# A change to a kernel

A Trainium2 kernel in Tile. Each change is traced through the code before it is run; then its result is given, and at the end why.

## The inputs

From the reference program:

~~~python
D_MODEL = 1024
BATCH = 1
SEQ = 256
DEPTH = 2
DEC_BATCH = 8
DEC_SEQ = 1
PAST_LEN = 256
PAGE_SIZE = 128
HEAD_DIM = 64
MIX_WIDTH = D_MODEL
A_HEADS = (MIX_WIDTH // 2) // HEAD_DIM
A_WIDTH = A_HEADS * HEAD_DIM
B_WIDTH = MIX_WIDTH - A_WIDTH
B_GROUPS = 4
B_GROUP_DIM = B_WIDTH // B_GROUPS
CHUNK = 128
MOBA_BLOCK = 256
MOBA_TOPK = 3
ROPE_THETA = 500000.0
ROPE_DIMS = HEAD_DIM // 4
C_HEADS = (MIX_WIDTH // 2) // HEAD_DIM
C_WIDTH = C_HEADS * HEAD_DIM
D_WIDTH = MIX_WIDTH - C_WIDTH
POOL_WINDOWS = (2, 4, 8, 16)
POOL_GROUPS = len(POOL_WINDOWS)
POOL_GROUP_DIM = D_WIDTH // POOL_GROUPS
POOL_STATE = max(POOL_WINDOWS) - 1
Q_BLOCK = 128
D_FF = ((8 * D_MODEL // 3 + 255) // 256) * 256
CONV_W = 3
EPS = 1e-6
kernel_name = "moba_gmlp_stickbreaking_pool_convffn_step"
~~~

The reference program's inputs, by name, type and shape:

~~~text
x_prompt: float32 [1, 256, 1024]
x_sample: float32 [8, 1, 1024]
cache_l0_kv: float32 [20, 128, 2, 8, 64]
cache_l1_kv: float32 [20, 128, 2, 8, 64]
page_table: int32 [8, 2]
state_l1_pool: float32 [8, 15, 512]
state_ffn_conv: float32 [2, 8, 2, 2816]
l0_norm: float32 [1024]
l0_w_in: float32 [1024, 2560]
l0_sgu_gain: float32 [512]
l0_sgu_w: float32 [4, 128, 128]
l0_sgu_b: float32 [4, 128]
l0_w_out: float32 [1024, 1024]
l1_norm: float32 [1024]
l1_w_in: float32 [1024, 2048]
l1_pool_w: float32 [4, 128, 128]
l1_pool_scale: float32 [512]
l1_w_out: float32 [1024, 1024]
ffn_norm: float32 [2, 1024]
ffn_w_gate: float32 [2, 1024, 2816]
ffn_w_up: float32 [2, 1024, 2816]
ffn_conv_w: float32 [2, 3, 2816]
ffn_conv_b: float32 [2, 2816]
ffn_w_down: float32 [2, 2816, 1024]
final_norm: float32 [1024]
~~~

## The kernel

This version passes the check below. Parts that the changes do not touch are left out, as marked.

~~~python
from contextlib import ExitStack
import numpy as np
import concourse.bass as bass
import concourse.tile as tile
from concourse import mybir
from concourse._compat import with_exitstack
F32 = mybir.dt.float32
F32R = mybir.dt.float32r
BF16 = mybir.dt.bfloat16
I32 = mybir.dt.int32
AF = mybir.ActivationFunctionType
ALU = mybir.AluOpType
AX = mybir.AxisListType
PSUM = bass.MemoryType.PSUM
P = 128
D = 1024
KD = D // P
SEQ = 256
NS = 8
T = SEQ + NS
HD = 64
NH = 8
PAST = 256
PAGE = 128
NPG = PAST // PAGE
NPHYS = 20
SPE = 2
DFF = 2816
NF = DFF // P
EPS = 1e-6
MMB = 4
KQ = 5
WARM = 18
TW = 272
TF = 80
TG = ((0, TF), (TF, T))
YD = ((0, 0, 4, 4), (0, 4, 8, 8), (1, 2, 4, 4), (1, 0, 2, 0), (1, 4, 6, 6), (1, 6, 8, 7))
NEG = -1e30
SCALE = HD ** -0.5
POOLW = (2, 4, 8, 16)
NST = 15
def _split_order(ms, ks, group):
    half = len(ks) // 2
    out = []
    head, rest = ms[:group], ms[group:]
    for part in (ks[:half], ks[half:]):
        for m in head:
            out += [(m, k) for k in part]
    for m in rest:
        out += [(m, k) for k in ks]
    return out
OPEN = (KD - 2) * NF + 14
def _phases():
# ... lines 54 to 63 left out
    ph = []
    for l, ins in enumerate((in0, in1)):
        ph.append((f"in{l}", _split_order(ins, k8, 4) if l else q0 + [(m, k) for m in in0[4:] for k in k8]))
        ph.append((f"out{l}", _split_order(m8, kb, 4)))
        ph.append((f"ff{l}", _split_order(ff, k8, 4)))
        dn = [(m, k) for m in m8 for k in kd[m[1] % 2]]
        if l:
            dn.insert(OPEN, dn.pop((KD - 1) * NF))
        ph.append((f"dn{l}", dn))
    return ph
_PHASES = _phases()
_NB = sum(len(o) for _, o in _PHASES)
AHEAD = _NB - KD * NF + OPEN
C8 = 6
_CHUNKS = [8] * C8 + [16] * ((_NB - 8 * C8) // 16)
assert sum(_CHUNKS) == _NB
_COLS = {"in0": {"q": 0, "k": 4, "v": 8, "bu": 12, "bv": 16}, "in1": {"q": 0, "k": 4, "v": 8, "u": 12}}
def _pack_weights(w_in0, w_out0, w_in1, w_out1, gate, up, down):
    def blocks(w):
        kt, mt = w.shape[0] // P, w.shape[1] // P
        return w.reshape(kt, P, mt, P).transpose(2, 0, 1, 3).reshape(mt * kt, P, P), kt
# ... lines 85 to 104 left out
    out, o = [], 0
    for c in _CHUNKS:
        out.append(allb[np.array(idx[o:o + c])].transpose(1, 0, 2).reshape(-1))
        o += c
    return out
_FIRST = [((0, 2), (0, 1)), ((2, 4), (1, 1)), ((4, 8), (1, 2)), ((8, 12), (2, 3)), ((12, 16), (3, 4)), ((0, 0), (4, 5)), ((0, 0), (5, 8))]
def _first_cols(i):
    (b, e), (m, n) = _FIRST[i]
    return (KD if i == 0 else 0), (e - b) * P, (n - m) * T
def _pack_first(gain, x, chunks):
    w = np.concatenate([c.reshape(P, -1) for c in chunks[:2]], 1)
    rows = []
    for i, ((b, e), (m, n)) in enumerate(_FIRST):
        rows.append(np.concatenate(([gain] if i == 0 else []) + [w[:, b * P:e * P], x[:, m:n].reshape(P, -1)], 1).reshape(-1))
    return np.concatenate(rows)
_VEC = {}
def _vec_layout():
    o = 0
    for n, w in (("n1", 8), ("f0", 8), ("f1", 8), ("fin", 8), ("sg", 4), ("ps", 4),
                 ("cw", 2 * 3 * NF), ("cb", 2 * NF), ("w00", 4), ("b00", 4)):
        _VEC[n] = (o, w)
        o += w
    return o
_NVEC = _vec_layout()
_CST = {}
def _consts():
    f = np.float32
    parts = []
    def add(name, a):
        full = np.zeros((P, a.shape[1]), f)
        full[: a.shape[0]] = a
        _CST[name] = (sum(x.shape[1] for x in parts), a.shape[1])
        parts.append(full)
# ... lines 138 to 142 left out
    C, S = np.ones((P, T), f), np.zeros((P, T), f)
# ... lines 144 to 148 left out
    _EDGE = np.zeros((P, 384), f)
    _EDGE[r[1:], r[1:]], _EDGE[r, 2 * P + r] = 1, 1
    _ROPE = np.ascontiguousarray(np.concatenate([C, S], 1))
# ... lines 152 to 158 left out
    add("icnt", np.concatenate([np.tile((f(1) / np.minimum(np.arange(16) + 1, w).astype(f))[None, :], (P, 1)) for w in POOLW], 1))
    return np.ascontiguousarray(np.concatenate(parts, 1))
_CST_ARR = _consts()
_INS = [
    ("w", ((_NB - 16) * P * P,)), ("xw", (P * (KD + 16 * P + KD * T),)), ("x", (P, KD * T)), ("vec", (P, _NVEC)), ("cst", _CST_ARR.shape), ("rope", (P, 2 * T)), ("edge", (P, 384)),
    ("kt0", (NPHYS, P, 512)), ("vp0", (NPHYS, P, 512)), ("vt0", (NPHYS, P, 512)), ("kt1", (NPHYS, P, 512)), ("vp1", (NPHYS, P, 512)), ("vt1", (NPHYS, P, 512)),
    ("cstate", (P, 2 * NF * 2 * NS)), ("pstate", (P, 4 * NS * 16)),
    ("sguw", (P, 512)), ("sgub", (P, 512)), ("poolw", (P, 512)),
]
_OUTS = [
    ("y", (P * KD * T,)), ("k0", (P, 4, T)), ("v0", (P, 4, T)), ("bvn", (P, 4, NS)),
    ("k1", (P, 4, T)), ("v1", (P, 4, T)), ("poolp", (P, 4, NST)), ("pools", (P, 4, NS, 16)),
    ("cv0", (P, NF, 10)), ("cv1", (P, NF, 10)), ("cs0", (P, NF, NS)), ("cs1", (P, NF, NS)),
]
@with_exitstack
def tile_decoder_step(ctx: ExitStack, tc: tile.TileContext, a):
# ... lines 175 to 179 left out
        def keep(i):
            return tc.keep_in_program_order(i) if fixed[0] else i
        def matmul(self, *x, **k):
            return self.keep(nc.tensor.matmul(*x, **k))
        def transpose(self, *x, **k):
            return self.keep(nc.tensor.transpose(*x, **k))
    pe = TensorE()
    con = ctx.enter_context(tc.tile_pool(name="con", bufs=1))
    rawp = ctx.enter_context(tc.tile_pool(name="rawp", bufs=3))
    wsp = ctx.enter_context(tc.tile_pool(name="wsp", bufs=4))
    up = ctx.enter_context(tc.tile_pool(name="up", bufs=27))
    pp = ctx.enter_context(tc.tile_pool(name="pp", bufs=6))
    sm = ctx.enter_context(tc.tile_pool(name="sm", bufs=3))
    drp = ctx.enter_context(tc.tile_pool(name="drp", bufs=1, space=bass.MemoryType.DRAM))
    psm = ctx.enter_context(tc.tile_pool(name="psm", bufs=MMB, space=PSUM))
    psa = ctx.enter_context(tc.tile_pool(name="psa", bufs=8 - MMB, space=PSUM))
    def f4(name, shape=(P, 4, T), dt=F32):
        return up.tile(list(shape), dt, tag="u", name=name)
    def mv(name):
        return [f4(f"{name}_{x}", (P, 4, TW), F32R) for x in "hl"]
    def hl(tiles, k):
        return tiles[k // 4][0][:, k % 4, :T], tiles[k // 4][1][:, k % 4, :T]
    def at(name):
        return psa.tile([P, 512], F32, tag="at", name=name)
    X = con.tile([P, KD, T], F32, name="X")
    VEC = con.tile([P, _NVEC], F32, name="VEC")
    CST = con.tile([P, _CST_ARR.shape[1]], F32, name="CST")
    PT = con.tile([1, NS * NPG], I32, name="PT")
    con.tile([P, 24], F32, name="room")
    CSTATE = con.tile([P, 2, 2, NF, NS], F32, name="CSTATE")
    C0 = con.tile([P, 2, NF, NS], F32, name="C0")
    PALL = con.tile([P, 4, NS, 16], F32, name="PALL")
    def mmb(name):
        return psm.tile([P, 512], F32, tag="mm", name=name)
    def vec(n):
        o, w = _VEC[n]
        return VEC[:, o:o + w]
    def cst(n):
        o, w = _CST[n]
        return CST[:, o:o + w]
    chunk_of, off = {}, 0
    coff = []
    for ci, c in enumerate(_CHUNKS):
        coff.append(off)
        for t in range(off // 8, (off + c) // 8):
            chunk_of[t] = ci
        off += c
    NT = _NB // 8
    raws, splits = {}, {}
    issued = [None]
    def late(dst, src):
        issued[0] = tc.keep_in_program_order(nc.sync.dma_start(dst, src))
    def behind(i, j):
        tc.add_manual_dep(i.ins, j.ins.name, mybir.DependencyInfo(mybir.DependencyClass.NoSync, mybir.DependencyReason.DATA), reason="order")
    def wtiles(tt):
        return [wsp.tile([P, 8 * P], F32R, tag=f"w{x}", name=f"w{x}{tt}") for x in "hl"]
    def raw(ci):
        if ci not in raws:
            n = _CHUNKS[ci] * P
            r = f4(f"raw{ci}", (P, n)) if ci < C8 else rawp.tile([P, n], F32, tag="raw", name=f"raw{ci}")
            o = (coff[ci] - 16) * P * P
            raws[ci] = r
            src = a["w"][o:o + P * n].rearrange("(p f) -> p f", p=P)
            for e in range(0, n, n // 2 if ci == 2 else n):
                d = slice(e, e + (n // 2 if ci == 2 else n))
                late(r[:, d], src[:, d])
        return raws[ci]
    LOOK, ahead = 3, {}
    pos = [0]
    def split(t):
        for tt in range(len(splits), min(t + (2 if t in (3, 20, 21, 108) else LOOK), NT - 1) + 1):
            ci = chunk_of[tt]
            for c in range(ci, min(ci + 3, len(_CHUNKS))):
                raw(c)
            o = (tt * 8 - coff[ci]) * P
            src = raws[ci][:, o:o + 8 * P]
            h, l = splits[tt] = wtiles(tt)
            for i, j in zip((s.activation(h, src, AF.Copy), v.tensor_tensor(l, src, h.bitcast(F32), ALU.subtract)), ahead.pop(tt, ())):
                behind(i, j)
        return splits[t]
    spare = (32, 40)
    four = []
    inner = {}
    opened = {}
    def within(i, j):
        for f in inner.pop((i, j), ()):
            f()
    def run(order, rhs, evac, hooks=None):
        hooks = sorted((hooks or {}).items())
        n = 0
        seen, left, ps = {}, {}, {}
        for m, k in order:
            left[m] = left.get(m, 0) + 1
        for m, k in order:
            i = pos[0]
            pos[0] += 1
            h, l = split(i // 8)
            c = (i % 8) * P
            if m not in ps:
                ps[m] = opened[m] = at(f"mm{i}") if i in spare else psm.tile([P, 512], F32, tag="mm", name=f"mm{i}")
                first = True
            else:
                first = False
            left[m] -= 1
            o = ps[m][:, :T]
            xh, xl = rhs(m, k)
            free = i >= AHEAD and m == ("o", KD - 1)
            pe.matmul(o, h[:, c:c + P], xh, start=first, stop=False, skip_group_check=free)
            if i < 4 * KD:
                four.append((o, h[:, c:c + P], l[:, c:c + P], xh, xl, m if left[m] == 0 else None))
                if len(four) == 4:
                    if i == 3:
                        turns = ((2, 0), (2, 1), (4, 0), (4, 1), (4, 2), (4, 3), (2, 2), (2, 3))
                    else:
                        turns = [(x, f) for x in ((4, 2) if i // 4 in (KQ - 1, KQ + 1, KQ + 2) else (2, 4)) for f in range(4)]
                    for j, (x, f) in enumerate(turns):
                        b, wh, wl, xh, xl, d = four[f]
                        pe.matmul(b, wl if x == 2 else wh, xh if x == 2 else xl, start=False, stop=d is not None and j > 3)
                    for b, _, _, _, _, d in four:
                        if d is not None:
                            evac(d, b)
                    four.clear()
            else:
                within(i, 0)
                pe.matmul(o, h[:, c:c + P], xl, start=False, stop=False, skip_group_check=free)
                within(i, 1)
                pe.matmul(o, l[:, c:c + P], xh, start=False, stop=left[m] == 0, skip_group_check=free)
                if left[m] == 0:
                    evac(m, o)
            n += 1
            while hooks and n >= round(8 * (hooks[0][0] + 1)):
                for f in hooks.pop(0)[1]:
                    f()
    orders = dict(_PHASES)
    regs = []
    def page_regs(n):
        i = len(regs)
        loads, vals = nc.values_load_multi_w_load_instructions(PT[0:1, i:i + n], [mybir.EngineType.SP], min_val=0, max_val=NPHYS - 1)
        for x in loads:
            behind(x, issued[0])
        regs.extend(vals)
    CS = f4("ropecs", (P, 2, T))
    first, o = [], 0
    for i in range(len(_FIRST)):
        g_, w_, x_ = _first_cols(i)
        n = g_ + w_ + x_
# ... lines 326 to 334 left out
    page_regs(2)
    late(CS, a["rope"].rearrange("p (c t) -> p c t", c=2))
    page_regs(2)
    raw(6)
    page_regs(2)
    late(CST, a["cst"])
    page_regs(2)
    raw(7)
    page_regs(2)
    late(VEC, a["vec"])
    page_regs(6)
    GAIN = first[0][0]
# ... lines 347 to 353 left out
    ones = con.tile([P, P], F32, name="ones")
    v.memset(ones, 1.0)
    onesr = con.tile([P, P], F32R, name="onesr")
    g.tensor_copy(onesr, ones)
    epst = con.tile([P, 1], F32, name="epst")
    v.memset(epst, EPS)
    def operand_tile(dst, m, src, gain, pin=False):
        h, l = dst[0][:, m % 4, :T], dst[1][:, m % 4, :T]
        i = s.activation(h, src, AF.Copy, scale=gain)
        j = v.scalar_tensor_tensor(l, src, gain, h.bitcast(F32), ALU.mult, ALU.subtract)
        if pin:
            tc.keep_in_program_order(i)
            tc.keep_in_program_order(j)
    class Norm:
        def __init__(self, name, two=False):
            self.name, self.two, self.last = name, two, []
            self.acc = None
            self.seeded = False
        def seed(self, x):
            self.acc, self.seeded = x, True
        def add(self, m, src=None):
            q = sm.tile([P, T], F32, tag="sq", name=f"sq_{self.name}{m}")
            i = s.activation(q, X[:, m, :] if src is None else src, AF.Square)
            if src is not None:
                tc.keep_in_program_order(i)
            if m == KD - 1 and self.two:
                self.last.append(q)
            elif self.acc is None:
                self.acc = q
            elif m == (0 if self.seeded else 1):
                n = sm.tile([P, T], F32, tag="acc", name=f"acc_{self.name}", bufs=2)
# ... lines 385 to 388 left out
        def finish(self, pin=False, cut=False, inv=False):
            if not cut:
                return rstd_of([self.acc] + self.last, 1.0 / D, self.name, pin, eps=not self.seeded)
            return rstd_of(cut_sum(self.acc, self.name), 1.0 / D, self.name, pin, w=onesr, inv=inv)
    cast = [None]
    def cut_sum(x, name, e=g, pin=False):
        if name in ("f0", "n1", "f1"):
            h, l = [pp.tile([P, 384], F32R, tag="p", name=f"acc{c}_{name}")[:, o:o + T] for c, o in (("h", 24), ("l", 16))]
        else:
            h, l = [sm.tile([P, T], F32R, tag="rz", name=f"acc{c}_{name}", bufs=4) for c in "hl"]
        cast[0] = s.activation(h, x, AF.Copy)
        if pin:
            tc.keep_in_program_order(cast[0])
            return [h, l], lambda: tc.keep_in_program_order(v.tensor_tensor(l, x, h.bitcast(F32), ALU.subtract))
        e.tensor_tensor(l, x, h.bitcast(F32), ALU.subtract)
        return [h, l]
    def rstd_of(parts, scale, name, pin=False, bank=None, w=None, inv=False, eps=True):
        p = (bank or at)(f"ns_{name}")
        for i, x in enumerate(parts):
            mm = pe.matmul(p[:, :T], ones if w is None else w, x, start=i == 0, stop=i == len(parts) - 1)
            if pin:
                tc.keep_in_program_order(mm)
        R = sm.tile([P, T], F32, tag="R", name=f"R_{name}", bufs=2)
        if inv:
            L = sm.tile([P, T], F32, tag="rinv", name=f"L_{name}", bufs=1)
# ... lines 414 to 418 left out
    def rstd_from(p, scale, name, eps=True, R=None):
        if R is None:
            R = sm.tile([P, T], F32, tag="R", name=f"R_{name}", bufs=2)
        s.activation(R, p[:, :T], AF.Ln, bias=epst if eps else 0.0, scale=scale)
        last[0] = s.activation(R, R, AF.Exp, scale=-0.5)
        return R
    last, held_by = [None], [None]
    def halves(h, l, src, pin=False):
        i = s.activation(h, src, AF.Copy)
        if pin:
            tc.keep_in_program_order(i)
        held_by[0] = v.tensor_tensor(l, src, h.bitcast(F32), ALU.subtract)
    def page_list(cache, name, turned=None):
        tiles, todo = [], []
        def load(i):
            if i % NPG == 0:
                tiles.append(f4(f"{name}_{i}", (P, NPG, 512)))
            src = cache if turned is None or i < NPG * SPE else turned
            late(tiles[i // NPG][:, i % NPG, :], src[bass.ds(regs[i], 1), :, :].rearrange("o p f -> (o p) f"))
        return tiles, [lambda i=i: load(i) for i in range(NS * NPG)]
    def drip_of(todo, n):
        def f():
            for _ in range(min(n, len(todo))):
                todo.pop(0)()
        return f
    def sample_z(name):
        qz = f4(f"qz_{name}", (P, 4, NS, 32))
        g.memset(qz, 0.0)
        return qz
    def sample_q(qz, q4, copy):
        flat = qz.rearrange("p t s c -> p t (s c)")
        for c in range(2):
            b = 64 * c
            copy(flat[b:b + 64, :, c::34], q4[b:b + 64, :, SEQ:T])
        return qz
    def sample_score(ps, qz, kt, seqs):
        for sq in seqs:
            for t in range(4):
                pe.matmul(ps[32 * t:32 * t + 32, :PAST].rearrange("p (g k) -> p g k", g=NPG), qz[:, t, sq, :],
                          kt[sq][:, :, t * P:(t + 1) * P], start=sq == 0, stop=sq == NS - 1, skip_group_check=True)
    def to_pz(src, fn):
        for pg in range(NPG):
            x = src[:, pg * P:(pg + 1) * P].rearrange("p (t x) -> p t x", x=32)[:, :, :2 * NS].rearrange("p t (s c) -> p t s c", c=2)
            s.activation(PZ[:, pg, :, 0:NH].rearrange("p s (t c) -> p t s c", c=2), x[:, :, :SPE], fn)
    def sample_av(st, pz, vtiles, name):
        pv = at(f"pv_{name}")
        for pg in range(NPG):
            for sq in range(SPE):
                j = 32 * (NPG * sq + pg)
                pe.matmul(pv[j:j + 32, :], pz[:, pg, sq, :], vtiles[sq][:, pg, :], start=True, stop=True, skip_group_check=True)
        s.activation(st["msk"], pv, AF.Copy)
    def sample_out(msk, name):
        part = sm.tile([P, 4, SPE, NPG], F32, tag="part", name=f"part_{name}", bufs=1)
        ps = [at(f"po_{name}{r}") for r in range(SPE)]
        for t in range(4):
            for r, po in enumerate(ps):
                o, a0 = (HF - 2) * t, r * HF
                pe.transpose(po[:, o:o + HF], msk[a0:a0 + HF, t * P:(t + 1) * P], ident[a0:a0 + HF, a0:a0 + HF])
        for r, po in enumerate(ps):
            for c in range(2):
                b = 64 * c
                s.activation(part[b:b + 64, :, r, :], po[b:b + 64, c:c + 4 * HF:NH].rearrange("p (t s g) -> p t s g", t=4, s=2)[..., 0], AF.Copy)
        return part
    def spread_of(name, st, pr, vtiles):
        zd = drp.tile([2 * (NS - SPE), 4, PAST], F32, name=f"zd_{name}")
        spread = {}
        def store():
            for t in range(4):
                late(zd[:, t], st[pr][32 * t + 2 * SPE:32 * t + 2 * NS, :PAST])
            st["osam"] = sm.tile([P, 4, NS], F32, tag="osam", name=f"osam_{name}", bufs=1)
        def load(i):
            pb = spread[i] = f4(f"pb{i}_{name}", (P, 4, PAST))
            for c in range(2):
                late(pb[64 * c:64 * c + 64], zd[2 * i + c].unsqueeze(0).to_broadcast([64, 4, PAST]))
        def value(n, then=None):
            i, t = n // 4, n % 4
            x = spread[i][:, t, :].rearrange("p (g k) -> p g k", g=NPG)
            j = v.tensor_tensor_reduce(out=x, in0=x, in1=vtiles[SPE + i][:, :, t * P:(t + 1) * P], scale=1.0, scalar=0.0,
                                       op0=ALU.mult, op1=ALU.add, accum_out=st["osam"][:, t, SPE + i:SPE + i + 1])
            tc.keep_in_program_order(j)
            if n == 4 * (NS - SPE) - 1 and then is not None:
                ahead[then] = cast[0], j
        return store, load, value
    PZ = con.tile([P, NPG, SPE, 32], F32, name="PZ")
    g.memset(PZ, 0.0)
    qz0 = sample_z("l0")
    HF = P // 2
    def turn(blocks, name, bank=None):
        ps = [(bank or at)(f"{name}_{r}") for r in range(2)]
        for i, x in enumerate(blocks):
            for r, p in enumerate(ps):
                a0 = r * HF
                pe.transpose(p[:, i * HF:(i + 1) * HF], x[a0:a0 + HF, :], ident[a0:a0 + HF, a0:a0 + HF])
        return ps
    def v_turn(vt, src, ts, name, bank=None, e=None):
        n = len(ts)
        ps = turn([src[:, t, kb * P:(kb + 1) * P] for kb in range(2) for t in ts], f"vtp_{name}{ts[0]}", bank)
        for r, p in enumerate(ps):
            d, x = vt.rearrange("p b (t r d) -> p b t r d", r=2, d=HF)[:, :, ts[0]:ts[0] + n, r, :], p[:, :2 * n * HF].rearrange("p (b t d) -> p b t d", b=2, t=n)
            if (e[r] if isinstance(e, tuple) else e) is v:
                held_by[0] = v.tensor_copy(d, x)
            else:
                s.activation(d, x, AF.Copy)
    def p_turn(dst, ws, name, pin=False, e=None, after=None, bank=None):
        ps = turn([w[:, i * P:(i + 1) * P] for w in ws for i in range(3)], name, bank)
        for r, p in enumerate(ps):
            d, x = dst.rearrange("p h (i r d) -> p (h i) r d", r=2, d=HF)[:, :, r, :], p[:, :6 * HF].rearrange("p (x d) -> p x d", d=HF)
            i = v.tensor_copy(d, x) if e is v else s.activation(d, x, AF.Copy)
            held_by[0] = i
            if pin:
                tc.keep_in_program_order(i)
            if after is not None:
                behind(i, after)
    def av(pav, vt, w, h):
        o = pav[64 * (h % 2):64 * (h % 2) + 64, :SEQ]
        pe.matmul(o, vt[:, 0, h * HD:(h + 1) * HD], w[:, :SEQ], start=True, stop=False)
        pe.matmul(o[:, P:], vt[:, 1, h * HD:(h + 1) * HD], w[:, SEQ:], start=False, stop=True)
    def gelu_set():
        tc.keep_in_program_order(s.preload_act_table_set("gelu_apprx_tanh_and_others"))
    def sigmoid_set():
        tc.keep_in_program_order(s.preload_act_table_set("sigmoid_and_others"))
    def lnexp():
        tc.keep_in_program_order(s.preload_act_table_set("natural_log_exp_and_others"))
    class Hooks(dict):
        def at(self, n, f, *args):
            self.setdefault(n, []).append(lambda: f(*args))
    def conv_prep(l):
        cw = vec("cw")
        w = lambda i: cw[:, (l * 3 + i) * NF:(l * 3 + i + 1) * NF].unsqueeze(2).to_broadcast([P, NF, NS])
        t = sm.tile([P, NF, NS], F32, tag="cprep", name=f"cprep{l}", bufs=1)
        g.tensor_tensor(C0[:, l], CSTATE[:, l, 0], w(0), ALU.mult)
        g.tensor_tensor(t, CSTATE[:, l, 1], w(1), ALU.mult)
        g.tensor_tensor(C0[:, l], C0[:, l], t, ALU.add)
        nc.sync.dma_start(a[f"cs{l}"], CSTATE[:, l, 1])
    def ffn(l, xg, R, down_evac, hooks=None):
        cw, cb = vec("cw"), vec("cb")
        wc = lambda i, j: cw[:, (l * 3 + i) * NF + j:(l * 3 + i) * NF + j + 1]
        cvo = sm.tile([P, NF, 10], F32, tag="cvo", name=f"cvo{l}", bufs=1)
        act = [mv(f"a{l}_{i}") for i in range((NF + 3) // 4)]
        half = {}
        def evac(m, o):
            n, j = m
            if n == "g":
                wk = f4(f"wk{l}_{j}", (P, 2, T))
                C = wk[:, 0, :]
                G = wk[:, 1, :]
# ... lines 565 to 574 left out
            else:
                wk = half.pop(j)
                C, A = wk[:, 0, :], wk[:, 1, :]
# ... lines 578 to 585 left out
    def residual(gain, name, operand=True, R=None, plain=False):
        xg = [mv(f"xg_{name}{i}") for i in range(2)] if operand else None
        nrm = Norm(name, not operand)
        def evac(m, o):
            m = m[1]
            if R is not None and not plain:
                z = sm.tile([P, T], F32, tag="rz", name=f"z_{name}{m}", bufs=4)
                v.tensor_tensor(z, o, R, ALU.mult)
                o = z
            if plain and m == KD - 1:
                end(o)
                return
            v.tensor_tensor(X[:, m, :], X[:, m, :], o, ALU.add)
            if operand:
                operand_tile(xg[m // 4], m, X[:, m, :], gain[:, m:m + 1])
            nrm.add(m)
            if not operand:
                s.activation(X[:, m, :], X[:, m, :], AF.Copy, scale=gain[:, m:m + 1])
        return xg, nrm, evac
    def pick(xg):
        return lambda m, k: hl(xg, k)
    def sub(ph, names):
        return [(m, k) for m, k in orders[ph] if m[0] in names]
# ... lines 609 to 611 left out
    def square(m):
        tc.keep_in_program_order(s.activation(sqw[m // 4][:, m % 4, :], xin[m], AF.Square))
    for tt in range(2):
        splits[tt] = wtiles(tt)
    def part(i, eng):
        (b, e), _ = _FIRST[i]
        h, l = [w[:, (b % 8) * P:(b % 8) * P + (e - b) * P] for w in splits[b // 8]]
        src = first[i][1]
        tc.keep_in_program_order(s.activation(h, src, AF.Copy) if eng is s else v.tensor_copy(h, src))
        return lambda: tc.keep_in_program_order(v.tensor_tensor(l, src, h.bitcast(F32), ALU.subtract))
    def whole(tt, cut=(0, 8)):
        if tt not in splits:
            splits[tt] = wtiles(tt)
        c = slice(cut[0] * P, cut[1] * P)
        h, l = [x[:, c] for x in splits[tt]]
        ci = chunk_of[tt]
        o = (tt * 8 - coff[ci]) * P
        src = raws[ci][:, o + c.start:o + c.stop]
        tc.keep_in_program_order(s.activation(h, src, AF.Copy))
        tc.keep_in_program_order(v.tensor_tensor(l, src, h.bitcast(F32), ALU.subtract))
    def operand(m):
        operand_tile(xg[m // 4], m, xin[m], GAIN[:, m:m + 1], pin=True)
# ... lines 634 to 649 left out
    whole(4)
    for m in range(4, KD):
        square(m)
    add = lambda o, x, y: tc.keep_in_program_order(v.tensor_tensor(o, x, y, ALU.add))
# ... lines 654 to 662 left out
    def norm0():
        p = at("ns_n0")
        def one(i):
            tc.keep_in_program_order(pe.matmul(p[:, :T], onesr, x0[i], start=i == 0, stop=i == 1))
        blk(38, one, 0)
        blk(40, one, 1)
        blk(40, lambda: root0(p))
    def root0(p):
        R = rstd_from(p, 1.0 / D, "n0")
        R0.append(R)
        for m, o in held[:4]:
            tc.keep_in_program_order(in0_evac(m, o))
        for i in range(2):
            j = tc.keep_in_program_order(v.tensor_tensor(rope[:, i, :], CS[:, i, :], R, ALU.mult))
        ahead[8] = last[0], j
        for m, o in held[4:]:
            in0_evac(m, o)
    maskb0 = con.tile([P, 384], BF16, name="maskb0")
    g.memset(maskb0[:, P:SEQ], 0.0)
    def masks():
        for b in (0, SEQ):
            tc.keep_in_program_order(s.activation(maskb0[:, b:b + P], cst("m0"), AF.Copy))
    q4, k4, v4 = f4("q4"), f4("k4"), f4("v4")
    bv4, bu4 = f4("bv4"), f4("bu4")
    shuf = [(i ^ 8) if i < 16 else i for i in range(32)]
    def in0_evac(m, o):
# ... lines 689 to 692 left out
        if n in "qk":
            d = (q4 if n == "q" else k4)[:, t, :]
            z = sm.tile([P, T], F32, tag="rz", name=f"rz_{n}{t}", bufs=4)
# ... lines 696 to 705 left out
        else:
            return v.tensor_tensor({"v": v4, "bv": bv4, "bu": bu4}[n][:, t, :], o, R0[0], ALU.mult)
    ktiles, kload = page_list(a["kt0"], "K0")
    vtiles, vload = page_list(a["vp0"], "V0", a["vt0"])
    st0 = {}
    vt = f4("vt0", (P, 2, 512))
    catA, catB = mv("catA0"), mv("catB0")
    def heads(t):
        return [(q4[b:b + 64, t, :], k4[b:b + 64, t, :]) for b in (0, 64)]
    def s_qk(t):
        pss, hd = [(mmb if t == 2 else at)(f"S0_{2 * t + i}") for i in range(2)], heads(t)
        for ps, (qh, kh) in zip(pss, hd):
            tc.keep_in_program_order(pe.matmul(ps[:, 0:P], qh[:, 0:P], kh[:, 0:P], start=True, stop=False, skip_group_check=True))
        for ps, (qh, kh) in zip(pss, hd):
            tc.keep_in_program_order(pe.matmul(ps[:, P:384], qh[:, P:SEQ], kh[:, 0:SEQ], start=False, stop=True, skip_group_check=True))
        if t == 3:
            for u in range(2):
                s_tr(u)
        for i, ps in enumerate(pss):
            s_soft(2 * t + i, ps)
    def s_soft(h, ps):
        st = sm.tile([P, 4], F32, tag="st", name=f"st0_{h}")
        pr = pp.tile([P, 384], F32, tag="p", name=f"p0_{h}")
        for i, c in enumerate((slice(0, P), slice(P, 384))):
            v.tensor_tensor_reduce(out=pr[:, c], in0=ps[:, c], in1=maskb0[:, c], scale=-1.0, scalar=-NEG, op0=ALU.add, op1=ALU.min, accum_out=st[:, i:i + 1])
        for i, c in enumerate((slice(0, P), slice(P, 384))):
            e = s.activation(pr[:, c], pr[:, c], AF.Exp, bias=st[:, i:i + 1], scale=-1.0, accum_out=st[:, 2 + i:3 + i])
            st0["exp", h, i] = e
# ... lines 734 to 739 left out
    def s_tr(t):
        pT = st0["pT", t] = f4(f"pT0_{t}", (P, 2, 384))
        p_turn(pT, [st0.pop(("p", 2 * t + i)) for i in range(2)], f"pt0_{t}", e=v if t > 1 else s, after=cast[0] if t < 2 else None, bank=mmb if t == 1 else None)
    def s_av(t):
        w = st0.pop(("pT", t))
        pav = at(f"pav0_{t}")
        for hh in range(2):
            av(pav, vt, w[:, hh, :], 2 * t + hh)
        halves(catA[0][:, t, :SEQ], catA[1][:, t, :SEQ], pav[:, :SEQ])
    L1 = PAST + 1
    def sm_soft():
        own = sm.tile([P, 4, 32], F32, tag="own", name="own", bufs=1)
# ... lines 752 to 758 left out
        st = sm.tile([P, 2], F32, tag="sts", name="sts", bufs=1)
        ahead[19] = st0["mu"], v.tensor_reduce(st[:, 0:1], pS[:, :L1], AX.X, ALU.max, negate=True)
        pr = pp.tile([P, L1], F32, tag="p", name="psamp")
# ... lines 762 to 764 left out
        ow = sm.tile([P, 4 * NS], F32, tag="ow", name="ow", bufs=1)
        v.tensor_scalar(ow, cst("sm"), pr[:, PAST:L1], None, ALU.mult)
        st0["ps"], st0["ow"] = pr, ow
    def sm_tr():
        pr = st0["ps"]
        pP = mmb("pP")
        for pg in range(NPG):
            pe.transpose(pP[:, pg * P:(pg + 1) * P], pr[:, pg * P:(pg + 1) * P], ident)
        to_pz(pP, AF.Copy)
        pO = mmb("pO")
        pe.matmul(pO[:, :4 * NS], cst("hs"), st0["ow"], start=True, stop=True)
        ob = sm.tile([P, 4, NS], F32, tag="ob", name="ob", bufs=1)
        s.activation(ob, pO[:, :4 * NS].rearrange("p (t s) -> p t s", s=NS), AF.Copy)
        st0["ob"] = ob
        st0["msk"] = f4("msk0", (P, 512))
    def sm_out():
        ob = st0["ob"]
        v.tensor_tensor(ob, ob, v4[:, :, SEQ:T], ALU.mult)
        part = sample_out(st0["msk"], "l0")
        v.tensor_tensor(st0["osam"][:, :, :SPE], part[..., 0], part[..., 1], ALU.add)
    def sm_cut():
        osam = st0["osam"]
        v.tensor_tensor(osam, osam, st0["ob"], ALU.add)
        halves(catA[0][:, :, SEQ:T], catA[1][:, :, SEQ:T], osam)
    sguc = f4("sguc", (P, 2, 4, P))
    def sgu_load():
        late(sguc[:, 0], a["sguw"].rearrange("p (g t) -> p g t", t=P))
        late(sguc[:, 1], a["sgub"].rearrange("p (g t) -> p g t", t=P))
    def sgu_mask():
        tril = sm.tile([P, P], F32, tag="tril", name="tril", bufs=1)
        tc.keep_in_program_order(v.tensor_scalar(tril, cst("m0"), 0.0, None, ALU.is_lt))
        v.tensor_tensor(tril, tril, ident, ALU.add)
        g.tensor_tensor(sguc[:, 0], sguc[:, 0], tril.unsqueeze(1).to_broadcast([P, 4, P]), ALU.mult)
    def sum4(e, t4, name):
        acc = sm.tile([P, T], F32, tag="acc", name=name, bufs=2)
        tc.keep_in_program_order(e.tensor_tensor(acc, t4[:, 0, :], t4[:, 1, :], ALU.add))
        e.tensor_tensor(acc, acc, t4[:, 2, :], ALU.add)
        st0["sum"] = e.tensor_tensor(acc, acc, t4[:, 3, :], ALU.add)
        return acc
    SUM1, SUM2 = v, v
    def gm_first():
        gelu_set()
        tc.keep_in_program_order(s.activation(bv4, bv4, AF.Gelu_apprx_tanh))
        lnexp()
    def gm_mean():
        st0["acc"] = cut_sum(sum4(SUM1, bv4, "bsum"), "bsum")
    def gm_var():
        pmu = mmb("pmu")
        for i, x in enumerate(st0["acc"]):
            pe.matmul(pmu[:, :T], onesr, x, start=i == 0, stop=i == 1)
        mu = sm.tile([P, T], F32, tag="sq", name="mu")
        i = s.activation(mu, pmu[:, :T], AF.Copy, scale=1.0 / 512)
        st0["mu"] = i
        behind(st0["exp", 5, 0], i)
        behind(st0["exp", 5, 1], i)
        ahead[18] = i, v.tensor_tensor(bv4, bv4, mu.unsqueeze(1).to_broadcast([P, 4, T]), ALU.subtract)
        sq4 = f4("sq4")
        s.activation(sq4, bv4, AF.Square)
        st0["acc"] = cut_sum(sum4(SUM2, sq4, "bsq"), "bsq", v)
    def gm_norm():
        Rb = rstd_of(st0["acc"], 1.0 / 512, "sgu", bank=mmb, w=onesr)
        for t in range(4):
            v.scalar_tensor_tensor(bv4[:, t, :], bv4[:, t, :], vec("sg")[:, t:t + 1], Rb, ALU.mult, ALU.mult)
        bvn = sm.tile([P, 4, NS], F32, tag="bvn", name="bvn", bufs=1)
        g.tensor_copy(bvn, bv4[:, :, SEQ:T])
        st0["bvn"] = bvn
        st0["vgt"] = f4("vgt", (P, 2, 512))
    def gm_tr():
        v_turn(st0["vgt"], bv4, range(4), "sgu", mmb, v)
    def gm_own():
        wide = lambda n: vec(n).unsqueeze(2).to_broadcast([P, 4, NS])
        bs = bv4[:, :, SEQ:T]
        g.tensor_tensor(bs, bs, wide("w00"), ALU.mult)
        g.tensor_tensor(bs, bs, wide("b00"), ALU.add)
    def gm_gate(t):
        pf = (at if t == 3 else mmb)(f"pf{t}")
        for c in range(2):
            pe.matmul(pf[:, c * P:(c + 1) * P], st0["vgt"][:, c, t * P:(t + 1) * P], sguc[:, 0, t, :], start=True, stop=True)
        v.tensor_tensor(bv4[:, t, :SEQ].rearrange("p (c t) -> p c t", c=2), pf[:, :SEQ].rearrange("p (c t) -> p c t", c=2),
                        sguc[:, 1, t, :].unsqueeze(1).to_broadcast([P, 2, P]), ALU.add)
        v.tensor_tensor(bu4[:, t, :], bu4[:, t, :], bv4[:, t, :], ALU.mult)
        halves(catB[0][:, t, :T], catB[1][:, t, :T], bu4[:, t, :])
    def gm_gelu():
        i = s.preload_act_table_set("gelu_apprx_tanh_and_others")
        tc.keep_in_program_order(i)
        behind(i, last[0])
        tc.keep_in_program_order(s.activation(bu4, bu4, AF.Gelu_apprx_tanh))
    hk = Hooks()
    fixed[0] = True
    blk = lambda b, f, *x: hk.at(b / 8 - 1, f, *x)
    def sm_q():
        st0["qz"] = sample_q(qz0, q4, lambda o, i: s.activation(o, i, AF.Copy))
    def sm_score():
        st0["sc"] = mmb("sc0")
        sample_score(st0["sc"], st0["qz"], ktiles, range(NS))
    def hold(tt):
        ahead[tt] = cast[0], held_by[0]
    def late_x(m):
        late(X[:, m, :], a["x"].rearrange("p (m t) -> p m t", t=T)[:, m, :])
    for n in range(8):
        blk(32 + 8 * n, drip_of(kload, 2))
        blk(92 + 6 * n, drip_of(vload, 2))
    for m in range(KD):
        blk(120 + 4 * m, late_x, m)
    norm0()
    blk(40, masks)
    blk(44, gm_first)
    blk(72, sm_q)
    for t in range(3):
        blk(104, s_qk, t)
    blk(128, s_qk, 3)
    blk(96, sgu_load)
    blk(136, sgu_mask)
    blk(100, gm_mean)
    blk(120, gm_var)
    blk(128, sm_score)
    blk(128, sm_soft)
    blk(132, gm_norm)
    blk(140, sm_tr)
    blk(141, gm_gelu)
    blk(143, lambda: nc.sync.dma_start(a["k0"], k4))
    blk(144, gm_tr)
    blk(144, s_tr, 2)
    blk(144, s_tr, 3)
    blk(144, hold, 21)
    blk(152, gm_own)
    for t in range(4):
        blk(152, gm_gate, t)
    blk(152, hold, 22)
    blk(159, lambda: sample_av(st0, PZ, vtiles, "l0"))
    blk(156, lambda: late(a["bvn"], st0["bvn"]))
    sm_store, sm_load, sm_value = spread_of("l0", st0, "ps", vtiles)
    blk(134, sm_store)
    for i, b in enumerate((136.0,136.0,136.0,136.0,153.0,153.0)):
        blk(b, sm_load, i)
    late_values = (158,158,158,158,160,160,160,160,160,160,160,160,160,160,160,160,160,160,160,160,160,160,160,160)
    for i, b in enumerate(late_values):
        if b <= 160:
            blk(b, sm_value, i)
    run(orders["in0"], pick(xg), in0_evac, hk)
    nc.sync.dma_start(a["v0"], v4)
    hk = Hooks()
    blk(4, sm_out)
    blk(4, lambda: v_turn(vt, v4, range(4), "v0", e=s))
    blk(4, sm_cut)
    blk(4, hold, 23)
    for i, b in enumerate(late_values):
        if b > 160:
            blk(b - 160, sm_value, i)
    blk(15, hold, 24)
    for t in range(4):
        blk(9, s_av, t)
    blk(24, lnexp)
    blk(20, lambda: late(CSTATE, a["cstate"].rearrange("p (l i j s) -> p l i j s", l=2, i=2, j=NF)))
    for l in range(2):
        blk(40, conv_prep, l)
# ... lines 921 to 923 left out
    R = nrm.finish(cut=True)
# ... lines 925 to 931 left out
    ffn(0, xg, R, evac, hk)
    late(PALL, a["pstate"].rearrange("p (g s i) -> p g s i", g=4, s=NS))
    xg = xg1
    q4, k4, v4 = f4("q4b"), f4("k4b"), f4("v4b")
    vt = f4("vt1", (P, 2, 512))
    catA, catB = mv("catA1"), mv("catB1")
    pw = f4("pw", (P, 4, P))
    late(pw, a["poolw"].rearrange("p (g d) -> p g d", d=P))
    plp = sm.tile([P, 4, NST], F32, tag="plp", name="plp", bufs=1)
    icnt = cst("icnt").rearrange("p (g i) -> p g i", g=4)
# ... lines 942 to 944 left out
    def norm1():
# ... lines 946 to 948 left out
        def one(i):
            pe.matmul(p[:, :T], onesr, x[i], start=i == 0, stop=i == 1)
        def last_one():
            nonlocal R
            one(1)
            R = rstd_from(p, 1.0 / D, "n1")
            sigmoid_set()
            R1[0] = R
            for m, o in early:
                in1_evac(m, o)
# ... lines 959 to 961 left out
    edge = f4("edge", (P, 384))
    late(edge, a["edge"])
    keeps = [con.tile([P, 385], F32, name=f"keep{i}") for i in range(2)]
    for z in keeps:
        g.memset(z[:, P:P + 1], 0.0)
        g.memset(z[:, 384:385], 0.0)
    def stick(w, z, t):
        n, keep = 384, keeps[t % 2]
        for a0, a1 in ((1, P), (P + 1, n)):
            s.activation(keep[:, a0:a1], z[:, a0:a1], AF.Sigmoid, scale=-1.0)
        s.activation(w, z, AF.Sigmoid)
        v.tensor_tensor_scan(keep[:, 1:n][:, ::-1], keep[:, 1:n][:, ::-1], edge[:, 1:][:, ::-1], 0.0, ALU.mult, ALU.max)
        v.tensor_tensor(w, w, keep[:, 1:], ALU.mult)
    def stick_all(w, z):
        n = PAST
        keep = pp.tile([P, n], F32, tag="p", name="keep_s")
        s.activation(keep, z, AF.Sigmoid, scale=-1.0)
        s.activation(w, z, AF.Sigmoid)
        v.tensor_tensor_scan(keep[:, ::-1], keep[:, ::-1], edge[:, P:P + 1].to_broadcast([P, n]), 1.0, ALU.mult, ALU.max)
        v.tensor_tensor(w[:, :n - 1], w[:, :n - 1], keep[:, 1:], ALU.mult)
    def z_qk(t):
        pss = [at(f"Z1_{2 * t + i}") for i in range(2)]
        hd = [(q4[b:b + 64, t, :], k4[b:b + 64, t, :]) for b in (0, 64)]
        for ps, (qh, kh) in zip(pss, hd):
            pe.matmul(ps[:, 0:P], qh[:, 0:P], kh[:, 0:P], start=True, stop=False, skip_group_check=True)
        for ps, (qh, kh) in zip(pss, hd):
            pe.matmul(ps[:, P:384], qh[:, P:SEQ], kh[:, 0:SEQ], start=False, stop=True, skip_group_check=True)
        for i, ps in enumerate(pss):
            w = st1["w", 2 * t + i] = pp.tile([P, 384], F32, tag="p", name=f"w1_{2 * t + i}")
            stick(w, ps[:, :384], 2 * t + i)
        if t == 3:
            lnexp()
    def z_tr(t, pin=False):
        pT = st1["pT", t] = f4(f"pT1_{t}", (P, 2, 384))
        p_turn(pT, [st1.pop(("w", 2 * t + hh)) for hh in range(2)], f"pt1_{t}", pin)
    def z_av(t):
        pav, pT = at(f"pav1_{t}"), st1.pop(("pT", t))
        for hh in range(2):
            av(pav, vt, pT[:, hh, :], 2 * t + hh)
        halves(catA[0][:, t, :SEQ], catA[1][:, t, :SEQ], pav[:, :SEQ])
    def zs_q():
        st1["qz"] = sample_q(qz1, q4, v.tensor_copy)
    def zs_score():
        ps = at("sc1")
        sample_score(ps, st1["qz"], ktiles, range(NS))
        w = st1["zs"] = pp.tile([P, PAST], F32, tag="p", name="zs")
        stick_all(w, ps[:, :PAST])
    def zs_tr():
        pP = mmb("pP1")
        for pg in range(NPG):
            pe.transpose(pP[:, pg * P:(pg + 1) * P], st1["zs"][:, pg * P:(pg + 1) * P], ident)
        to_pz(pP, AF.Copy)
        st1["msk"] = f4("msk1", (P, 512))
    def zs_out():
        osam = st1["osam"]
        part = sample_out(st1["msk"], "l1")
        v.tensor_tensor(osam[:, :, :SPE], part[..., 0], part[..., 1], ALU.add)
        halves(catA[0][:, :, SEQ:T], catA[1][:, :, SEQ:T], osam, True)
    PW = 16
    U, A, B = [f4(f"pool{x}", (P, 4, PW + SEQ)) for x in "uab"]
# ... lines 1022 to 1024 left out
    def pool_in(t, o):
        v.tensor_tensor(U[:, t, PW:], o[:, :SEQ], R[:, :SEQ], ALU.mult)
        v.tensor_tensor(PALL[:, t, :, NST], o[:, SEQ:T], R[:, SEQ:T], ALU.mult)
    def pool_sum():
        g.tensor_copy(plp, U[:, :, PW + SEQ - NST:])
        src = U
        for t, W in enumerate(POOLW):
# ... lines 1032 to 1035 left out
            hd = sm.tile([P, 16], F32, tag="hd", name=f"hd{t}", bufs=2)
            v.tensor_tensor(hd[:, :W], src[:, t, PW:PW + W], icnt[:, t, :W], ALU.mult)
            v.tensor_tensor(pl[:, t, :W], hd[:, :W], U[:, t, PW:PW + W], ALU.subtract)
            ss = sm.tile([P, NS], F32, tag="ss", name=f"ss{t}", bufs=2)
            v.tensor_reduce(ss, PALL[:, t, :, 16 - W:16], AX.X, ALU.add)
            v.scalar_tensor_tensor(pl[:, t, SEQ:T], ss, 1.0 / W, PALL[:, t, :, NST], ALU.mult, ALU.subtract)
    def pool_cut():
        st1["pw"] = f4("pwr", (P, 2, 4, P), F32R)
        st1["pl"] = mv("plr")
        for src, h, l in ((pw, st1["pw"][:, 0], st1["pw"][:, 1]), (pl, *(i[:, :, :T] for i in st1["pl"]))):
            s.activation(h, src, AF.Copy)
            v.tensor_tensor(l, src, h.bitcast(F32), ALU.subtract)
    def pool_mix(t):
        pm = mmb(f"pm{t}")
        w = [st1["pw"][:, i, t, :] for i in range(2)]
        x = [i[:, t, :T] for i in st1["pl"]]
        for i, j in ((0, 0), (0, 1), (1, 0)):
            pe.matmul(pm[:, :T], w[i], x[j], start=i + j == 0, stop=i == 1)
        hh, ll = catB[0][:, t, :T], catB[1][:, t, :T]
        gs = vec("ps")[:, t:t + 1]
        s.activation(hh, pm[:, :T], AF.Copy, scale=gs)
        i = v.scalar_tensor_tensor(ll, pm[:, :T], gs, hh.bitcast(F32), ALU.mult, ALU.subtract)
        if t == 3:
            ahead[111] = cast[0], i
    def in1_evac(m, o):
        n, t = m
        if R1 == [None]:
            early.append((m, o))
            return
        if n == "q":
            v.scalar_tensor_tensor(q4[:, t, :], o, SCALE, R, ALU.mult, ALU.mult)
        elif n == "u":
            pool_in(t, o)
        else:
            v.tensor_tensor((k4 if n == "k" else v4)[:, t, :], o, R, ALU.mult)
    hk = Hooks()
    fixed[0] = True
    blk = lambda b, f, *x: hk.at(b / 8 - 1, f, *x)
    blk(19, norm1)
    blk(33, pool_sum)
    for n in range(8):
        blk(40 + 8 * n, drip_of(vload, 2))
    blk(72, zs_q)
    blk(80, z_qk, 0)
    blk(80, zs_score)
    blk(93, zs_tr)
    zs_store, zs_load, zs_value = spread_of("l1", st1, "zs", vtiles)
    blk(90, zs_store)
    for i, b in enumerate((91.0,91.0,92.0,106.0,118.0,118.0)):
        blk(b, zs_load, i)
    for i, b in enumerate((107,110,112,112,112,113,114,116,116,116,116,116,117,117,120,120,120,120,127.9,127.9,127.9,127.9,127.9,127.9)):
        blk(b, zs_value, i, 113)
    blk(93, z_qk, 1)
    blk(93, z_tr, 0)
    blk(105, z_tr, 1, True)
    blk(105, z_qk, 2)
    blk(105, lambda: sample_av(st1, PZ, vtiles, "l1"))
    blk(117, z_qk, 3)
    blk(117, z_tr, 2)
    blk(84, late, a["poolp"], plp)
    blk(84, late, a["pools"], PALL)
    blk(112, late, a["k1"], k4)
    blk(74, pool_cut)
    for i, b in enumerate((109, 111, 113, 115)):
        blk(b, pool_mix, i)
    blk(117, lambda: v_turn(vt, v4, range(0, 2), "v1", mmb))
    run(orders["in1"], pick(xg), in1_evac, hk)
    hk = Hooks()
    blk(6, z_tr, 3, True)
    blk(6, lambda: v_turn(vt, v4, range(2, 4), "v1", mmb))
    blk(6, zs_out)
    for t in range(4):
        blk(11, z_av, t)
    blk(12, late, a["v1"], v4)
    xg, nrm, evac = residual(vec("f1"), "f1")
    run(orders["out1"], pick([catA, catB]), evac, hk)
    fixed[0] = False
    R, RI = nrm.finish(cut=True, inv=True)
    gelu_set()
    _, nrm, evac = residual(vec("fin"), "fin", operand=False, R=R, plain=True)
    def over_r(m):
        if m == 0:
            E = sm.tile([P, T], F32, tag="rz", name="eps_r", bufs=4)
            s.activation(E, RI, AF.Square, scale=(EPS * D / P) ** 0.5)
            nrm.seed(E)
        tc.keep_in_program_order(v.tensor_tensor(X[:, m, :], X[:, m, :], RI, ALU.mult))
    def add_x():
        o = opened["o", KD - 1][:, :T]
        tc.keep_in_program_order(v.tensor_tensor(o, o, X[:, KD - 1, :], ALU.add))
    hk = Hooks()
    for m in range(KD):
        hk.at(((m - (m == KD - 1)) * NF + 8) / 8 - 1, over_r, m)
    hk.at((OPEN + 1) / 8 - 1, add_x)
    HV = [slice(*c) for c in TG]
    fin4 = f4("fin4", (P, 2, T))
    keep = tc.keep_in_program_order
    def end(o):
        for c in HV:
            keep(s.activation(fin4[:, 0, c], o[:, c], AF.Square))
        keep(v.tensor_scalar(X[:, KD - 1, :], o, vec("fin")[:, KD - 1:KD], None, ALU.mult))
    ffn(1, xg, R, evac, hk)
    ns = [at(f"ns_end{i}") for i in range(2)]
    for i, c in enumerate(HV):
        keep(pe.matmul(ns[i][:, c], ones, nrm.acc[:, c], start=True, stop=False))
    for i, c in enumerate(HV):
        keep(pe.matmul(ns[i][:, c], ones, fin4[:, 0, c], start=False, stop=True))
    r = fin4[:, 1, :]
    for i, c in enumerate(HV):
        keep(s.activation(fin4[:, 0, c], ns[i][:, c], AF.Ln, bias=0.0, scale=1.0 / D))
        if i:
            keep(s.activation(r[:, c], fin4[:, 0, c], AF.Exp, scale=-0.5))
        keep(s.activation(ns[i][:, c], fin4[:, 0, c], AF.Exp, scale=-0.5))
    o = P * KD * TF
    out = [a["y"][:o].rearrange("(p m t) -> p m t", p=P, m=KD), a["y"][o:].rearrange("(p m t) -> p m t", p=P, m=KD)]
    Y = []
    for i, (h, m, e, x) in enumerate(YD):
        n = TG[h][1] - TG[h][0]
        y = f4(f"yo{i}", (P, e - m, n))
# ... lines 1154 to 1156 left out
        Y.append(y)
    for i, (h, m, e, x) in enumerate(YD):
        keep((s if x < e else nc.sync).dma_start(out[h][:, m:e, :], Y[i]))
def _lay(inp):
# ... lines 1161 to 1164 left out
    vecs = {"n1": col(f["l1_norm"]), "f0": col(f["ffn_norm"][0]), "f1": col(f["ffn_norm"][1]),
            "fin": col(f["final_norm"]), "sg": col(f["l0_sgu_gain"]), "ps": col(f["l1_pool_scale"]),
            "cw": col(f["ffn_conv_w"].reshape(-1)), "cb": col(f["ffn_conv_b"].reshape(-1)),
            "w00": np.tile(f["l0_sgu_w"][:, 0, 0][None, :], (P, 1)), "b00": np.tile(f["l0_sgu_b"][:, 0][None, :], (P, 1))}
    ws = _pack_weights(f["l0_w_in"], f["l0_w_out"], f["l1_w_in"], f["l1_w_out"], f["ffn_w_gate"], f["ffn_w_up"], f["ffn_w_down"])
    xt = x.T.reshape(KD, P, T).transpose(1, 0, 2)
    return {
        "w": np.concatenate(ws[2:]),
        "xw": _pack_first(col(f["l0_norm"]), xt, ws),
        "x": xt.reshape(P, KD * T),
        "vec": np.concatenate([vecs[n] for n in _VEC], 1),
        "cst": _CST_ARR,
# ... lines 1177 to 1184 left out
        "sgub": np.tile(f["l0_sgu_b"].reshape(1, 512), (P, 1)),
        "poolw": f["l1_pool_w"].transpose(1, 0, 2).reshape(P, 512),
    }
def kernel(**inputs):
# ... lines 1189 to 1193 left out
    for n, arr in lay.items():
        arr = np.ascontiguousarray(arr)
        arrays["in_" + n] = arr
        aps[n] = nc.dram_tensor("in_" + n, arr.shape, mybir.dt.from_np(arr.dtype), kind="ExternalInput").ap()
    for n, shape in _OUTS:
        aps[n] = nc.dram_tensor("out_" + n, shape, F32, kind="ExternalOutput").ap()
# ... lines 1200 to 1202 left out
    o = {n: np.asarray(r.results[0]["out_" + n]) for n, _ in _OUTS}
    n = P * KD * TF
    y = np.concatenate([x.reshape(P, KD, -1).transpose(2, 1, 0) for x in (o["y"][:n], o["y"][n:])]).reshape(T, D)
    def kv(k, w):
        st = np.stack([o[k].transpose(2, 1, 0).reshape(T, NH, HD), o[w].transpose(2, 1, 0).reshape(T, NH, HD)], 1)
        return st[None, :SEQ], st[SEQ:, None]
    kv0p, kv0s = kv("k0", "v0")
    kv1p, kv1s = kv("k1", "v1")
    bvn = o["bvn"].transpose(2, 1, 0).reshape(NS, 1, 512)
    poolp = o["poolp"].transpose(2, 1, 0).reshape(1, NST, 512)
    pools = o["pools"][..., 1:].transpose(2, 3, 1, 0).reshape(NS, NST, 512)
    cvp, cvs = [], []
    for l in range(2):
# ... lines 1216 to 1218 left out
        cvs.append(np.stack([cs, cv[2:10]], 1))
    out = (y[None, :SEQ], y[SEQ:, None], kv0p, kv0s, bvn, kv1p, kv1s, poolp, pools, np.stack(cvp), np.stack(cvs))
    return tuple(np.ascontiguousarray(z) for z in out)
~~~

## The check

Each version is built for the chip and then run in the instruction-level simulator with its race detector on. The run must end, and the outputs must be finite and agree with the reference within bounds. A version can fail by a data race, a semaphore race, a deadlock, NaN or inf, wrong values, a read of memory that it has not written, or a refusal by the build. The simulator fills memory that was never written with NaN and refuses most reads of bytes that still belong to an earlier tile. Tile gives a tile its slot at its first write; tiles of one tag take their slots in the order in which the code first writes them, while other ready work may be reordered; a deadlock over slots is found when the kernel is built. The race detector takes semaphore waits and drains, with what follows from them, as order. Queue order serves between TensorE's matmuls and transposes, except in the row-tile case below; on another engine it does not order a compute instruction's write after an earlier compute instruction's read, whatever the distance. It also counts as data races, when nothing orders them, two engines on one PSUM bank and 32-partition quadrant, reads included; two matmuls from different row tiles of one tiling mode into one bank and quadrant; and two Pool instructions in which different Q7 cores both read or both write the same 16 partitions, the cores being counted from each operand's start partition. A wait on an engine's compute instruction covers its earlier compute instructions. Most reads of SBUF or PSUM bytes last written under another tensor's name are refused, padding included.

## Change 1, to the kernel above

~~~diff
--- before.py
+++ after.py
@@ -249,7 +249,7 @@
     def split(t):
         for tt in range(len(splits), min(t + (2 if t in (3, 20, 21, 108) else LOOK), NT - 1) + 1):
             ci = chunk_of[tt]
-            for c in range(ci, min(ci + 3, len(_CHUNKS))):
+            for c in range(ci, min(ci + (2 if tt in (20, 21, 22, 108) else 3), len(_CHUNKS))):
                 raw(c)
             o = (tt * 8 - coff[ci]) * P
             src = raws[ci][:, o:o + 8 * P]
@@ -830,7 +830,7 @@
         st0["bvn"] = bvn
         st0["vgt"] = f4("vgt", (P, 2, 512))
     def gm_tr():
-        v_turn(st0["vgt"], bv4, range(4), "sgu", mmb, v)
+        v_turn(st0["vgt"], bv4, range(4), "sgu", mmb, (v, s))
     def gm_own():
         wide = lambda n: vec(n).unsqueeze(2).to_broadcast([P, 4, NS])
         bs = bv4[:, :, SEQ:T]
@@ -860,12 +860,12 @@
     def hold(tt):
         ahead[tt] = cast[0], held_by[0]
     def late_x(m):
-        late(X[:, m, :], a["x"].rearrange("p (m t) -> p m t", t=T)[:, m, :])
+        late(X[:, m:m + 4], a["x"].rearrange("p (m t) -> p m t", t=T)[:, m:m + 4])
     for n in range(8):
         blk(32 + 8 * n, drip_of(kload, 2))
         blk(92 + 6 * n, drip_of(vload, 2))
-    for m in range(KD):
-        blk(120 + 4 * m, late_x, m)
+    for m in range(0, KD, 4):
+        blk(153, late_x, m)
     norm0()
     blk(40, masks)
     blk(44, gm_first)
@@ -895,9 +895,9 @@
     blk(156, lambda: late(a["bvn"], st0["bvn"]))
     sm_store, sm_load, sm_value = spread_of("l0", st0, "ps", vtiles)
     blk(134, sm_store)
-    for i, b in enumerate((136.0,136.0,136.0,136.0,153.0,153.0)):
+    for i, b in enumerate((136.0,136.0,136.0,136.0,152.0,152.0)):
         blk(b, sm_load, i)
-    late_values = (158,158,158,158,160,160,160,160,160,160,160,160,160,160,160,160,160,160,160,160,160,160,160,160)
+    late_values = (150,150,160,160,160,160,160,160,160,160,160,160,160,160,160,160,160,160,160,160,160,160,160,160)
     for i, b in enumerate(late_values):
         if b <= 160:
             blk(b, sm_value, i)
@@ -1081,9 +1081,9 @@
     blk(93, zs_tr)
     zs_store, zs_load, zs_value = spread_of("l1", st1, "zs", vtiles)
     blk(90, zs_store)
-    for i, b in enumerate((91.0,91.0,92.0,106.0,118.0,118.0)):
+    for i, b in enumerate((91.0,91.0,92.0,103.0,103.0,118.0)):
         blk(b, zs_load, i)
-    for i, b in enumerate((107,110,112,112,112,113,114,116,116,116,116,116,117,117,120,120,120,120,127.9,127.9,127.9,127.9,127.9,127.9)):
+    for i, b in enumerate((109.5,112.0,112.0,112,112,112,114,114,114,116,116,116,116,118,120,120,120,121,121,121,127.9,127.9,127.9,127.9)):
         blk(b, zs_value, i, 113)
     blk(93, z_qk, 1)
     blk(93, z_tr, 0)
@@ -1092,8 +1092,6 @@
     blk(105, lambda: sample_av(st1, PZ, vtiles, "l1"))
     blk(117, z_qk, 3)
     blk(117, z_tr, 2)
-    blk(84, late, a["poolp"], plp)
-    blk(84, late, a["pools"], PALL)
     blk(112, late, a["k1"], k4)
     blk(74, pool_cut)
     for i, b in enumerate((109, 111, 113, 115)):
@@ -1107,6 +1105,8 @@
     for t in range(4):
         blk(11, z_av, t)
     blk(12, late, a["v1"], v4)
+    blk(40, late, a["poolp"], plp)
+    blk(40, late, a["pools"], PALL)
     xg, nrm, evac = residual(vec("f1"), "f1")
     run(orders["out1"], pick([catA, catB]), evac, hk)
     fixed[0] = False
~~~

### Trace

1. Hunks in the diff's order.
- `split`: for tt 20, 21, 22 and 108, two chunks are requested instead of three (tag `raw`, 3 slots, SP queue).
- `gm_tr`: `e` becomes `(v, s)`; this touches two `mm` banks and `vgt`.
- `late_x`: two DMAs of four rows of `X`, both at block 153, replace eight.
- Layer 0: `sm_load` 4 and 5 move from 153 to 152 (tag `u`), and values 0 and 1 go to 150, the rest to 160.
- Layer 1: `zs_load` 3, 4 and 5 are at 103, 103 and 118. The value schedule is a new tuple, touching `pb`, V tiles and `osam_l1`.
- The `poolp` and `pools` stores move from in1 block 84 to out1 block 40.

2. Could a split read a chunk that was never requested? Chunks 0 to 5 hold one tile each, later ones two. tt=20 is in chunk 6+7=13, tt=22 in 14, tt=24 in 15. tt=18 already requests 12, 13 and 14. Now tt=20 and tt=21 ask for 13 and 14, tt=22 asks for 14 and 15, and tt=23 for 14, 15 and 16. tt=108 is in chunk 57 and asks for 57 and 58; tt=109 asks for 59. The loop always starts at `ci`, so the source exists and the order stays ascending. Raw(15) needs raw(12)'s slot, read by tiles 18 and 19, which are already split.

3. Is `v_turn` able to take the tuple? `(e[r] if isinstance(e, tuple) else e) is v` picks VectorE for r=0 and ScalarE for r=1. Each r has its own bank `ps[r]`, so these two copies share no bank. The destinations are `[:, :, ts, r, :]`, disjoint halves of `vgt`, and ScalarE may read PSUM and write SBUF fp32. `held_by` is set at r=0, then overwritten by the VectorE copies of `s_tr` 2 and 3 before `hold(21)`. Function Copy is filler in every table set by the Trainium skill's ScalarE page, so the gelu table is no obstacle.

4. Does the `X` load cover all rows? `range(0, KD, 4)` gives m=0 and 4, so rows 0:4 and 4:8. Source and destination are both [128, 4, 264]. The printed first use of `X` in residual work is `v.tensor_tensor(X[:, m, :], X[:, m, :], o, ALU.add)`, written later in out0, and Tile adds the wait. Closed on the printed lines.

5. Can pb4 and pb5 at 152 lock the `u` slots? Hooks of equal key run in insertion order, and `gm_own`, the four `gm_gate` calls and `hold(22)` were inserted before the loads. Before catB the live tiles are about xg 4, v4/bv4/bu4 3, V 8, sguc 1, vgt 1, pT 4 and pb 4, that is 25. CatB makes 27. The gates then free vgt, sguc, bv4 and bu4, leaving 23, and pb4 and pb5 make 25. Msk0 at 159 makes 26 of 27. No other printed `u` first write lies between 152 and 153, so the tag order is as before. The gates need no raw(15), which now stands behind these loads on SP.

6. Layer 0 values: 0 and 1 at 150 read `spread[0]`, loaded at 136, and V tile 2, loaded by drips at 104. `osam` is made by the store hook at 134. The tuple holds two 150s and twenty-two 160s, 24 in all, matching 4*(8-2)=24. All fire at or before n=160. Closed.

7. Layer 1 loads: pb3 and pb4 at 103 follow the store at 90. Live `u` tiles there are roughly xg 4, q/k/v 3, V 8, pwr and plr 3, edge 1, pT 1 and pb 5, 25. PT1_1 and msk1 reach 27, and `sample_av` releases V0 and V1 before catB at 109. That fits, with `pool_sum` partly unseen. Pb5 at 118 precedes its values 20 onward at 127.9.

8. Layer 1 values, counted by hand: 109.5 (n=0); 112 five times (n=1..5); 114 three times (6..8); 116 three times (9..11); 118 (12); 120 three times (13..15); 121 three times (16..18); 127.9 four times (19..22). That is 1+5+3+3+1+3+3+4 = 23. The removed tuple: 107, 110, three 112, 113, 114, five 116, two 117, four 120, six 127.9, which is 1+1+3+1+1+5+2+4+6 = 24. The constant of the passing code is 24, and the new tuple is one short.

9. What does n=23 do? `i, t = n // 4, n % 4` gives i=5, t=3. Its accumulator output is `osam[:, 3, 7:8]` on 128 partitions. It also sets `ahead[113]`; `ahead.pop(tt, ())` tolerates the absence, so only an ordering hint goes.

10. Does another line write `osam_l1[:, 3, 7]`? `zs_out` writes `osam[:, :, :SPE]`, columns 0 and 1 only. Values 0 to 22 write columns 2 to 6 fully and column 7 for t=0, 1, 2. `store` only calls `sm.tile`; there is no memset. So column 7 of t=3 is unwritten.

11. Is it read? `zs_out` at out1 block 6 runs `halves(catA[0][:, :, SEQ:T], catA[1][:, :, SEQ:T], osam, True)`: an ACTIVATE Copy over all [128, 4, 8] elements, then a subtract over the same. Tag `osam` has `bufs=1`, so `osam_l1` occupies the bytes of `osam_l0`, whose last writer used another tensor's name. The read of that element is refused.

12. The moved pool stores: `blk` looks up the current `hk`, and block 40 lies within out1's 64. `plp` and `PALL` have no printed writer after the in1 work. The DMAs read them under their own names. Closed.

13. Ranking: the missing 24th value is certain on every schedule, as no instruction writes that column. The slot counts of steps 5 and 7 show no cycle, and the build has no printed reason to refuse. The forecast is that the simulator stops at the ScalarE copy in layer 1's `zs_out`, reading a column of `osam_l1` that still holds layer 0's tile.

Verdict before the run: it reads memory that it has not written, or goes out of bounds (chance of passing: 3 in 100).

### Result

The version passed the check.

## Why change 1 passed

A near version read memory that it had not written, or went out of bounds:

~~~text
RuntimeError: Attempt to read data for sbuf tensor osam_l0_1211 (id: 158) accessed memory that's partially uninitialized
~~~

From that version to this one:

~~~diff
--- before.py
+++ after.py
@@ -250,5 +250,5 @@
         for tt in range(len(splits), min(t + (2 if t in (3, 20, 21, 108) else LOOK), NT - 1) + 1):
             ci = chunk_of[tt]
-            for c in range(ci, min(ci + (2 if tt == 108 else 3), len(_CHUNKS))):
+            for c in range(ci, min(ci + (2 if tt in (20, 21, 22, 108) else 3), len(_CHUNKS))):
                 raw(c)
             o = (tt * 8 - coff[ci]) * P
@@ -831,5 +831,5 @@
         st0["vgt"] = f4("vgt", (P, 2, 512))
     def gm_tr():
-        v_turn(st0["vgt"], bv4, range(4), "sgu", mmb, v)
+        v_turn(st0["vgt"], bv4, range(4), "sgu", mmb, (v, s))
     def gm_own():
         wide = lambda n: vec(n).unsqueeze(2).to_broadcast([P, 4, NS])
@@ -861,10 +861,10 @@
         ahead[tt] = cast[0], held_by[0]
     def late_x(m):
-        late(X[:, m, :], a["x"].rearrange("p (m t) -> p m t", t=T)[:, m, :])
+        late(X[:, m:m + 4], a["x"].rearrange("p (m t) -> p m t", t=T)[:, m:m + 4])
     for n in range(8):
         blk(32 + 8 * n, drip_of(kload, 2))
         blk(92 + 6 * n, drip_of(vload, 2))
-    for m in range(KD):
-        blk(120 + 4 * m, late_x, m)
+    for m in range(0, KD, 4):
+        blk(153, late_x, m)
     norm0()
     blk(40, masks)
@@ -896,7 +896,7 @@
     sm_store, sm_load, sm_value = spread_of("l0", st0, "ps", vtiles)
     blk(134, sm_store)
-    for i, b in enumerate((136.0,136.0,136.0,136.0,153.0,153.0)):
+    for i, b in enumerate((136.0,136.0,136.0,136.0,152.0,152.0)):
         blk(b, sm_load, i)
-    late_values = (150,150,150,150,152.9,152.9,152.9,152.9,152.9,160,160,160,160,160,160,160,160,160,160,166,166,166,166,166)
+    late_values = (150,150,160,160,160,160,160,160,160,160,160,160,160,160,160,160,160,160,160,160,160,160,160,160)
     for i, b in enumerate(late_values):
         if b <= 160:
@@ -1084,5 +1084,5 @@
     for i, b in enumerate((91.0,91.0,92.0,103.0,103.0,118.0)):
         blk(b, zs_load, i)
-    for i, b in enumerate((109.5,112.0,112.0,112,112,112,114,114,114,116,116,116,118,120,120,120,120,120,120,121,127.9,127.9,127.9,127.9)):
+    for i, b in enumerate((109.5,112.0,112.0,112,112,112,114,114,114,116,116,116,116,118,120,120,120,121,121,121,127.9,127.9,127.9,127.9)):
         blk(b, zs_value, i, 113)
     blk(93, z_qk, 1)
~~~

The easiest place to break is the layer 0 accumulator tile `osam`. Nothing clears it: `sm_value` fills columns 2 to 7 one element column at a time, `sm_out` fills `[:, :, :SPE]`, and `sm_cut` then reads it whole in `v.tensor_tensor(osam, osam, st0["ob"], ALU.add)`. `sm_cut` stands at block 4 of the out0 run, so all 24 values must be written earlier in the code.

The new `late_values` holds 2 entries of 150 and 22 of 160. All meet `if b <= 160`, so they are hooks of the in0 run and are issued by its end. `in0` has 20 output tiles of 8 blocks, and n reaches 160.

The near version had 4 of 150, 5 of 152.9, 10 of 160 and 5 of 166. The last five became `blk(b - 160, ...)`, block 6, after `sm_cut` at block 4. Values 19 to 23, which are column 6 at t=3 and column 7 at every t, were therefore unwritten at the read. The message names `osam_l0` as "partially uninitialized", which fits. The reading instruction is not named; `sm_cut`'s add is likely.

The deciding rule comes from the check's text and the message: bytes must be written before they are read. Tile follows the code's order for that dependency.

Layer 1 is complete too: its tuple gives 1+5+3+4+1+3+3+4 = 24 values, all before `zs_out`.

On a chip. No chip run of this version is shown, and a pass in the simulator leaves that open.

The trace in hindsight. Step 8 went wrong. It counted `116` "three times" in the layer 1 value tuple; the tuple has four, followed by one `118`, so the total is 24 and not 23. The miscount was taken as a fact and never checked against a second tally, though the removed tuple and `4 * (NS - SPE)` both gave 24. Enumerating the printed entries one by one would have shown it before the run.

Steps 9, 10, 11 and 13 inherit the error. Value n=23 is issued at 127.9, it writes `osam[:, 3, 7:8]`, and it does set `ahead[113]`. The copy in `zs_out` reads a fully written tile. Step 10 is also loose in saying that `store` only calls `sm.tile`: it first issues four DMAs from `st[pr]` to `zd`, though none of them writes `osam`. The fault that step 13 ranked as certain does not exist in the passing version.

Step 6 counted layer 0 correctly and closed it with "All fire at or before n=160", but never named the reader that makes this matter, `blk(4, sm_cut)` in the next run. Writing down that deadline would have shown the real risk and that it is met.

To carry over. When a change reschedules the hooks that fill an uncleared accumulator tile piece by piece, enumerate every entry of the tuple against the number of pieces, and compare the last entry with the hook position of the first whole-tile reader.
